# A change to a kernel

A Trainium2 kernel in Tile. Each change is traced through the code before it is run; then its result is given, and at the end why.

## The inputs

From the reference program:

~~~python
D_MODEL = 1024
BATCH = 1
SEQ = 256
DEPTH = 2
DEC_BATCH = 8
DEC_SEQ = 4
PAST_LEN = 2048
PAGE_SIZE = 128
SWA_HEADS = 8
SWA_KV_HEADS = 2
SWA_HEAD_DIM = 64
SWA_WINDOW = 128
ROPE_DIM = SWA_HEAD_DIM // 4
ROPE_THETA = 500000.0
LRU_WIDTH = 512
LRU_BLOCKS = 8
LRU_BLOCK_W = LRU_WIDTH // LRU_BLOCKS
LRU_CONV_W = 4
LRU_C = 8.0
GLA_HEADS = 4
GLA_DK = 64
GLA_DV = 128
GLA_RANK = 16
GLA_TAU = 16.0
GLA_CHUNK = 32
N_MEM = 256
MEM_HEADS = 4
MEM_HEAD_DIM = 128
D_FF = 2816
FFN_CONV_W = 3
EPS = 1e-6
NEG = -1e30
F32 = jnp.float32
SWA_Q = SWA_HEADS * SWA_HEAD_DIM
SWA_KV = SWA_KV_HEADS * SWA_HEAD_DIM
SWA_GROUP = SWA_HEADS // SWA_KV_HEADS
GLA_K = GLA_HEADS * GLA_DK
GLA_V = GLA_HEADS * GLA_DV
MEM_W = MEM_HEADS * MEM_HEAD_DIM
IN_SPLITS = (SWA_Q, SWA_KV, SWA_KV, LRU_WIDTH, LRU_WIDTH, GLA_K, GLA_K, GLA_V, GLA_V, GLA_RANK, D_MODEL, D_MODEL, D_MODEL)
IN_COLS = sum(IN_SPLITS)
kernel_name = 'hybrid_swa_rglru_gla_memxattn_convffn_step'
~~~

The reference program's inputs, by name, type and shape:

~~~text
x_prompt: float32 [1, 256, 1024]
x_sample: float32 [8, 4, 1024]
cache_swa_k: float32 [2, 8, 128, 2, 64]
cache_swa_v: float32 [2, 8, 128, 2, 64]
state_lru_h: float32 [2, 8, 512]
state_lru_conv: float32 [2, 8, 3, 512]
state_gla_s: float32 [2, 8, 4, 64, 128]
cache_mem_k: float32 [2, 8, 256, 4, 128]
cache_mem_v: float32 [2, 8, 256, 4, 128]
state_ffn_conv: float32 [2, 8, 2, 5632]
mem_prompt: float32 [1, 256, 1024]
norm_mix_g: float32 [2, 1024]
w_in: float32 [2, 1024, 6416]
swa_qn_g: float32 [2, 64]
swa_kn_g: float32 [2, 64]
swa_sink: float32 [2, 8]
lru_conv_w: float32 [2, 4, 512]
lru_conv_b: float32 [2, 512]
lru_wa: float32 [2, 8, 64, 64]
lru_ba: float32 [2, 512]
lru_wx: float32 [2, 8, 64, 64]
lru_bx: float32 [2, 512]
lru_lambda: float32 [2, 512]
gla_wa2: float32 [2, 16, 256]
gla_ba: float32 [2, 256]
gla_on_g: float32 [2, 128]
w_branch_a: float32 [2, 512, 1024]
w_branch_b: float32 [2, 512, 1024]
w_branch_c: float32 [2, 512, 1024]
w_out: float32 [2, 1024, 1024]
norm_x_g: float32 [2, 1024]
norm_mem_g: float32 [2, 1024]
x_wq: float32 [2, 1024, 512]
x_wk: float32 [2, 1024, 512]
x_wv: float32 [2, 1024, 512]
x_qn_g: float32 [2, 128]
x_kn_g: float32 [2, 128]
x_wo: float32 [2, 512, 1024]
norm_ffn_g: float32 [2, 1024]
ffn_w_up: float32 [2, 1024, 5632]
ffn_conv_w: float32 [2, 3, 5632]
ffn_conv_b: float32 [2, 5632]
ffn_w_down: float32 [2, 2816, 1024]
~~~

## The kernel

This version passes the check below. Parts that the changes do not touch are left out, as marked.

~~~python
from contextlib import ExitStack
import numpy as np
import concourse.bass as bass
import concourse.tile as tile
from concourse import mybir
from concourse._compat import with_exitstack
F32 = mybir.dt.float32
F32R = mybir.dt.float32r
I32 = mybir.dt.int32
AF = mybir.ActivationFunctionType
ALU = mybir.AluOpType
AX = mybir.AxisListType
P = 128
L = 2
D = 1024
KD = D // P
NP_ = 256
NB = 8
NS = 4
T = NP_ + NB * NS
TB = 96
EPS = 1e-6
NEG = -1e30
I_Q, I_K, I_V, I_XB, I_YB, I_QC, I_KC, I_VC, I_RC, I_G = 0, 4, 5, 6, 10, 14, 16, 18, 22, 26
N_IN = I_G + 24
FT = 22
C_GM, C_GX, C_GF, C_GMEM = 0, 8, 16, 24
C_QN, C_KN, C_SKP, C_SKS = 32, 33, 34, 42
C_LCW, C_LCB, C_LBA, C_LBX, C_LAM = 43, 59, 63, 67, 71
C_GBA, C_GON, C_XQN, C_XKN = 75, 77, 78, 79
C_FCW, C_FCB = 80, 212
C_QNP = 256
N_PRM = 257
FIRST = 5000
AHEAD = 600
RATE = [
    dict(swa=2, gla=2), dict(swa=4, gla=2), dict(swa=4, gla=2), dict(swa=4, gla=2), dict(swa=4, gla=2.5),
    dict(swa=4, gla=3, lru=3), dict(swa=4, gla=3, lru=3), dict(swa=4, gla=3, lru=3),
    dict(gla=3, lru=3), dict(gla=3, lru=4), dict(gla=4), dict(gla=4),
]
_CONST = dict(ident=P, one32=32, two32=32, ones=1, perm=P, sel=4 * P, rc=T, rs=T, m0=P, m1=2 * P, ms=132, mb=2 * NB, gm=P,
              gs=32, rst=T, kb=NB)
N_URGENT = P + 65
_OFF = {}
N_CONST = 0
for _k, _n in _CONST.items():
    _OFF[_k] = N_CONST
    N_CONST += _n
WL = 3 + NP_ + NB * 7
WO = WL - 3
WF = 2 + NP_ + NB * 6
WFO = WF - 2
@with_exitstack
def trunk(ctx: ExitStack, tc: tile.TileContext, a: dict):
    nc = tc.nc
    V, A, PE, G = nc.vector, nc.scalar, nc.tensor, nc.gpsimd
    cp = ctx.enter_context(tc.tile_pool(name="cp", bufs=1))
    wp = ctx.enter_context(tc.tile_pool(name="wp", bufs=4))
    sp = ctx.enter_context(tc.tile_pool(name="sp", bufs=15))
    kp = ctx.enter_context(tc.tile_pool(name="kp", bufs=5))
    gp = ctx.enter_context(tc.tile_pool(name="gp", bufs=8))
    tp = ctx.enter_context(tc.tile_pool(name="tp", bufs=3))
    mp = ctx.enter_context(tc.tile_pool(name="mp", bufs=2, space=bass.MemoryType.PSUM))
    ps_ = ctx.enter_context(tc.tile_pool(name="ps", bufs=4, space=bass.MemoryType.PSUM))
    uid, loads = [0], [0]
    def nm(s):
        uid[0] += 1
        return f"{s}{uid[0]}"
    def s5(dt=F32):
        return sp.tile([P, 4 * WL], dt, tag="s5", name=nm("s5"))
    def s5t(dt=F32):
        return s5(dt)[:, : 4 * T].rearrange("p (k t) -> p k t", t=T)
    def s5v(n, w, dt=F32):
        return s5(dt)[:, : n * w].rearrange("p (k t) -> p k t", t=w)
    def s4(n, w):
        return kp.tile([P, 1024], F32, tag="s4", name=nm("s4"))[:, : n * w].rearrange("p (k t) -> p k t", t=w)
    def sm(shape, tag, bufs=3, dt=F32):
        return tp.tile(shape, dt, tag=tag, bufs=bufs, name=nm(tag))
    def m1(n=T, dt=F32):
        return tp.tile([P, T], dt, tag="m1", bufs=8, name=nm("m1"))[:, :n]
    def g2(w):
        return gp.tile([P, 2, WF], F32, tag="g", name=nm("g")).rearrange("p k t -> p (k t)")[:, :w]
    def psm():
        return ps_.tile([P, 512], F32, tag="sm", name=nm("sm"))
    def pmm():
        return mp.tile([P, 2, 512], F32, tag="mm", name=nm("mm"))
    X = cp.tile([P, KD, T], F32, name="X")
    prm = cp.tile([P, L, N_PRM], F32, name="prm")
    cst = cp.tile([P, N_CONST], F32, name="cst")
    with tc.high_priority(FIRST):
        warm = cp.tile([P, 2], F32, name="warm")
        V.memset(warm, 0.0)
        A.activation(warm[:, 1:2], warm[:, 0:1], AF.Exp)
        nc.sync.dma_start(prm[:, 0, :KD], a["prm"][:, 0, :KD])
        nc.sync.dma_start(X[:, 0:2, :], a["x"][:, 0:2, :])
# ... lines 96 to 101 left out
    nc.sync.dma_start(prm[:, 1], a["prm"][:, 1])
    def cc(k, rows=P):
        return cst[0:rows, _OFF[k] : _OFF[k] + _CONST[k]]
    ident = cc("ident")
    ones = cc("ones")
    xh = cp.tile([P, KD, T], F32R, name="xh")
    xl = cp.tile([P, KD, T], F32R, name="xl")
    sp8 = cp.tile([P, L, 4], F32, name="sp8")
    rm = cp.tile([P, 2], F32, name="rm")
    rmb = cp.tile([P, NP_], F32, name="rmb")
    def weights(src, ahead=AHEAD):
        n = src.shape[1]
        loads[0] += 1
        with tc.high_priority(FIRST * 3 // 4 if loads[0] == 1 else ahead):
            st = wp.tile([P, 1024], F32, tag="wst", bufs=4, name=nm("wst"))
            hi = wp.tile([P, 1024], F32R, tag="whi", bufs=3, name=nm("whi"))
            lo = wp.tile([P, 1024], F32R, tag="wlo", bufs=3, name=nm("wlo"))
            nc.sync.dma_start(st[:, :n], src)
            A.copy(hi[:, :n], st[:, :n])
            V.tensor_sub(lo[:, :n], st[:, :n], hi[:, :n].bitcast(F32))
        return hi, lo
    pace = dict(rates={}, chains={}, credit={})
    def tick():
        for c, n in pace["rates"].items():
            if c in pace["chains"]:
                pace["credit"][c] = pace["credit"].get(c, 0.0) + n / 4
                while pace["credit"][c] >= 1:
                    pace["credit"][c] -= 1
                    pace["chains"][c].step(1)
    def mm3(out, wh, wl, bh, bl, first, last):
        PE.matmul(out, wh, bh, start=first, stop=False)
        PE.matmul(out, wh, bl, start=False, stop=False)
        PE.matmul(out, wl, bh, start=False, stop=last)
    def proj(out, src, nk, bh, bl):
        hi, lo = weights(src)
        for k in range(nk):
            w = slice(k * P, (k + 1) * P)
            mm3(out, hi[:, w], lo[:, w], bh(k), bl(k), k == 0, k == nk - 1)
            if k % 4 == 3:
                tick()
    def split(hi, lo, src):
        A.copy(hi, src)
        V.tensor_sub(lo, src, hi.bitcast(F32))
    def rsqrt(ss, shape, scale):
        n = int(np.prod(shape[1:]))
        def t_(tag):
            t = sm([P, 32], tag)[: shape[0], :n]
            return t if len(shape) == 2 else t.rearrange("p (a b) -> p a b", a=shape[1])
        v, y, t = t_("rv"), t_("ry"), t_("rt")
        V.tensor_scalar(v, ss, scale, EPS, ALU.mult, ALU.add)
        V.tensor_scalar(y.bitcast(I32), v.bitcast(I32), -0.5, 1597463007.0, ALU.mult, ALU.add)
        for _ in range(3):
            V.tensor_mul(t, y, y)
            V.scalar_tensor_tensor(t, t, -0.5, v, ALU.mult, ALU.mult)
            V.scalar_tensor_tensor(y, t, 1.5, y, ALU.add, ALU.mult)
        return y
    def flip(src, n, bw):
        pt = psm()
        for b in range(n):
            PE.transpose(pt[:bw, b * P : (b + 1) * P], src[:, b * bw : (b + 1) * bw], ident)
        return pt[:bw, : n * P].rearrange("p (b j g) -> p b j g", j=4, g=32)
    def norm_prep(l, col):
        pss = psm()
        for k in range(KD):
            g = prm[:, l, col + k : col + k + 1]
            A.activation(xh[:, k, :], X[:, k, :], AF.Copy, scale=g)
            V.scalar_tensor_tensor(xl[:, k, :], X[:, k, :], g, xh[:, k, :].bitcast(F32), ALU.mult, ALU.subtract)
        for k in range(KD):
            sq = m1()
            if loads[0]:
                A.activation(sq, X[:, k, :], AF.Square)
            else:
                G.tensor_mul(sq, X[:, k, :], X[:, k, :])
            q = 32 * (k % 4)
            PE.matmul(pss[q : q + 32, :T], cc("one32"), sq, start=(k < 4), stop=(k >= 4), skip_group_check=True)
        ss = m1()
        A.copy(ss, pss[:, :T])
        pt = flip(ss, 3, TB)
        sr = sm([P, 3], "sr")[:TB]
        V.tensor_reduce(sr, pt[:, :, :, 0], AX.X, ALU.add)
        r = rsqrt(sr, [TB, 3], 1.0 / D)
        pb = psm()
        for b in range(3):
            PE.transpose(pb[:, b * TB : (b + 1) * TB], r[:, b : b + 1].to_broadcast([TB, P]), ident[:TB, :TB])
        rbc = sm([P, T], "rbc", 2)
        A.copy(rbc, pb[:, :T])
        return rbc
    def bc(ap, n):
        return ap.unsqueeze(1).to_broadcast([ap.shape[0], n, ap.shape[1]])
    def head_norm(src, n, ng, scale, nt=T, bw=TB):
        sq = s5()[:, : n * nt].rearrange("p (j t) -> p j t", t=nt)
        A.activation(sq, src, AF.Square)
        pss = psm()
        for j in range(n):
            PE.matmul(pss[32 * j : 32 * j + 32, :nt], cc("one32") if ng == 1 else cc("two32"), sq[:, j], start=True,
                      stop=True, skip_group_check=True)
        yield
        ss = m1(nt)
        A.copy(ss[: 32 * n], pss[: 32 * n, :nt])
        nb = nt // bw
        pt = psm()
        for b in range(nb):
            PE.transpose(pt[:bw, b * P : b * P + 32 * n], ss[: 32 * n, b * bw : (b + 1) * bw], ident[: 32 * n, : 32 * n])
        yield
        cols = pt[:bw, : nb * P].rearrange("p (b j g) -> p b j g", j=4, g=32)[:, :, :n, :ng]
        v = sm([P, 32], "rc")[:bw, : nb * n * ng]
        V.tensor_copy(v.rearrange("p (b j g) -> p b j g", j=n, g=ng), cols)
        r = rsqrt(v, [bw, nb * n * ng], scale)
        yield
        return r
    def spread(r, n, j):
        pb = psm()
        for b in range(3):
            o = b * n + j
            PE.transpose(pb[:, b * TB : (b + 1) * TB], r[:, o : o + 1].to_broadcast([TB, P]), ident[:TB, :TB])
        return pb[:, :T]
    def spread2(r, n):
        pr = psm()
        for b in range(3):
            PE.transpose(pr[: 2 * n, b * TB : (b + 1) * TB], r[:, b * 2 * n : (b + 1) * 2 * n], ident[:TB, :TB])
        rows = m1()[: 2 * n]
        A.copy(rows, pr[: 2 * n, :T])
        def on_rows(j):
            pb = psm()
            PE.matmul(pb[:, :T], cc("sel", 2 * n)[:, j * P : (j + 1) * P], rows, start=True, stop=True)
            return pb[:, :T]
        return on_rows
    def sample(ap):
        return ap.rearrange("p (b s) -> p b s", s=NS)
    def diag(ap):
        return ap.rearrange("p h (b x) -> p h b x", x=36)[:, :, :, :NS]
    def derived():
        lam = prm[:, :, C_LAM : C_LAM + 4]
        e_ = sm([P, L, 4], "sl0", 1)
        d_ = sm([P, L, 4], "sl1", 1)
        q_ = sm([P, L, 4], "sl2", 1)
        A.activation(e_, lam, AF.Abs)
        A.activation(e_, e_, AF.Exp, scale=-1.0)
        V.tensor_scalar(d_, e_, 2.0, None, ALU.add)
        V.reciprocal(d_, d_)
        V.tensor_mul(d_, e_, d_)
        V.tensor_mul(q_, d_, d_)
        V.tensor_scalar(e_, q_, 1.0 / 17.0, None, ALU.mult)
        for n in (15, 13, 11, 9, 7, 5, 3):
            V.scalar_tensor_tensor(e_, e_, 1.0 / n, q_, ALU.add, ALU.mult)
        V.scalar_tensor_tensor(e_, e_, 1.0, d_, ALU.add, ALU.mult)
        V.tensor_scalar(d_, lam, -1.0, 0.0, ALU.mult, ALU.max)
        V.tensor_scalar(e_, e_, -16.0, None, ALU.mult)
        V.scalar_tensor_tensor(sp8, d_, -8.0, e_, ALU.mult, ALU.add)
    def swa(l, Q, KV):
        kf, vf = KV[:, 0, :], KV[:, 1, :]
        pv = psm()
        for b in range(2):
            PE.transpose(pv[:, b * P : (b + 1) * P], vf[:, b * P : (b + 1) * P], ident)
        PE.transpose(pv[:32, 2 * P : 3 * P], vf[:, NP_:T], ident)
        vt = m1(2 * P).rearrange("p (b d) -> p b d", d=P)
        vs = m1(P)[:32]
        A.copy(vt, pv[:, : 2 * P].rearrange("p (b d) -> p b d", d=P))
        A.copy(vs, pv[:32, 2 * P : 3 * P])
        sq = s5t()
        A.activation(sq, Q, AF.Square)
        pq = psm()
        for b in range(2):
            for j in range(4):
                o = b * 8 + j * 2
                PE.matmul(pq[:, o : o + 2], sq[:, j, b * P : (b + 1) * P], cc("two32")[:, :2], start=True, stop=True)
        sblk = m1(2 * P)
        G.memset(sblk, 0.0)
        sb5 = sblk.rearrange("p (b v j s) -> p b v j s", b=NB, v=2, j=4)
        for kv in range(2):
            rows = slice(kv * 64, kv * 64 + 64)
            G.tensor_copy(sb5[rows, :, kv, :, :], sq[rows, :, NP_:T].rearrange("p j (b s) -> p b j s", s=NS))
        for g in range(2):
            PE.matmul(pq[:, 16 + g : 17 + g], sblk[:, g * P : (g + 1) * P], ones, start=True, stop=True)
        rk = yield from head_norm(KV[:, 0:1, :], 1, 2, 1.0 / 64)
        k_rows = spread2(rk, 1)
        rq = rsqrt(pq[:, :18], [P, 18], 1.0 / 64)
        rqs = sm([P, 2], "rqs", 1)
        rqh = sm([P, 2, 2, 4], "rqh", 1)
        V.tensor_scalar(rqh, rq[:, :16].rearrange("p (b j v) -> p b v j", b=2, v=2), 0.125, None, ALU.mult)
        V.tensor_scalar(rqs, rq[:, 16:18], 0.125, None, ALU.mult)
        yield
        qc, qs_ = m1(), m1()
        V.tensor_scalar(qc, cc("rc"), prm[:, l, C_QN : C_QN + 1], None, ALU.mult)
        V.tensor_scalar(qs_, cc("rs"), prm[:, l, C_QNP : C_QNP + 1], None, ALU.mult)
        def rope(x, c, s):
            pr = psm()
            PE.matmul(pr[:, :T], cc("perm"), x, start=True, stop=True)
            t = m1()
            V.tensor_mul(t, pr[:, :T], s)
            V.tensor_mul(x, x, c)
            V.tensor_add(x, x, t)
        V.scalar_tensor_tensor(kf, kf, prm[:, l, C_KN : C_KN + 1], k_rows(0), ALU.mult, ALU.mult)
        rope(kf, cc("rc"), cc("rs"))
        yield
        for j in range(4):
            rope(Q[:, j, :], qc, qs_)
            yield
        oh, ol = s5t(F32R), s5t(F32R)
        for blk in range(2):
            nk = P * (blk + 1)
            qs = slice(blk * P, (blk + 1) * P)
            sink = prm[:, l, C_SKP : C_SKP + 8]
            mask = cc("m1") if blk else cc("m0")
            mx = sm([P, 8], "mx")
            den = sm([P, 8], "den")
            es = sm([P, 8], "es")
            pp = []
            for kv in range(2):
                rows = slice(kv * 64, kv * 64 + 64)
                pt = s5v(4, 2 * P)
                pp.append(pt)
                hb = 2 if blk else 4
                for j0 in range(0, 4, hb):
                    pscore = psm()
# ... lines 317 to 319 left out
                    for j in range(j0, j0 + hb):
                        sc = pscore[:, (j - j0) * nk : (j - j0 + 1) * nk]
                        V.tensor_tensor_reduce(out=pt[:, j, :nk], in0=sc, in1=mask,
                                               scale=rqh[:, blk, kv, j : j + 1], scalar=-3e38, op0=ALU.add,
                                               op1=ALU.max, accum_out=mx[:, kv * 4 + j : kv * 4 + j + 1])
                    yield
            V.tensor_tensor(mx, mx, sink, ALU.max)
            V.tensor_sub(es, sink, mx)
            V.tensor_scalar(mx, mx, -1.0, None, ALU.mult)
            A.activation(es, es, AF.Exp)
            for kv in range(2):
                for j in range(4):
                    h = kv * 4 + j
                    A.activation(pp[kv][:, j, :nk], pp[kv][:, j, :nk], AF.Exp, bias=mx[:, h : h + 1],
                                 accum_out=den[:, h : h + 1])
                yield
            V.tensor_add(den, den, es)
            V.reciprocal(den, den)
            po = psm()
            for kv in range(2):
# ... lines 340 to 343 left out
                ptt = s5v(2, 4 * P)
                for kb in range(blk + 1):
                    ptr = psm()
                    for j in range(4):
                        PE.transpose(ptr[:, j * P : (j + 1) * P], pp[kv][:, j, kb * P : (kb + 1) * P], ident)
                    if kb == 0:
                        A.copy(ptt[:, kb, :], ptr)
                    else:
                        V.tensor_copy(ptt[:, kb, :], ptr)
                    yield
                for kb in range(blk + 1):
                    PE.matmul(po[rows, :], vt[:, kb, rows], ptt[:, kb, :], start=(kb == 0), stop=(kb == blk))
                yield
            pov = po.rearrange("p (j t) -> p j t", t=P)
            A.copy(oh[:, :, qs], pov)
            V.tensor_sub(ol[:, :, qs], pov, oh[:, :, qs].bitcast(F32))
            yield
# ... lines 361 to 363 left out
        nc.sync.dma_start(vc, a["swav"][l])
        qblk = m1(2 * P)
        G.memset(qblk, 0.0)
        qblk = qblk.rearrange("p (b v j s) -> p b v j s", b=NB, v=2, j=4)
# ... lines 368 to 373 left out
        for b in range(NB):
            r = 32 * (b % 4)
            o = 132 * (b // 4)
            PE.matmul(pscore[r : r + 32, o : o + 132], qblk[:, b].rearrange("p v j s -> p (v j s)"), ks[:, b, :],
                      start=True, stop=True)
        pt = m1(264).rearrange("p (g k) -> p g k", k=132)
        mx = sm([P, 8], "mx")[:, :2]
        den = sm([P, 8], "den")[:, :2]
        es = sm([P, 8], "es")[:, :2]
        for g in range(2):
            V.tensor_tensor_reduce(out=pt[:, g, :], in0=pscore[:, g * 132 : g * 132 + 132], in1=cc("ms"),
                                   scale=rqs[:, g : g + 1], scalar=-3e38, op0=ALU.add, op1=ALU.max, accum_out=mx[:, g : g + 1])
        yield
        sink = prm[:, l, C_SKS : C_SKS + 1]
        V.tensor_scalar(mx, mx, sink, -1.0, ALU.max, ALU.mult)
        A.activation(es, mx, AF.Exp, bias=sink)
        for g in range(2):
            A.activation(pt[:, g, :], pt[:, g, :], AF.Exp, bias=mx[:, g : g + 1], accum_out=den[:, g : g + 1])
        yield
        V.tensor_add(den, den, es)
        V.reciprocal(den, den)
        for g in range(2):
            V.tensor_scalar(pt[:, g, :], pt[:, g, :], den[:, g : g + 1], None, ALU.mult)
        pn = sm([P, 2, NB, NS], "pn", 1)
        mb = cc("mb").rearrange("p (g b) -> p g b", b=NB)
        for g in range(2):
            V.tensor_mul(pn[:, g], pt[:, g, P : P + NS].unsqueeze(1).to_broadcast([P, NB, NS]),
                         mb[:, g].unsqueeze(2).to_broadcast([P, NB, NS]))
        ptr = psm()
        for g in range(2):
            PE.transpose(ptr[:, g * P : (g + 1) * P], pt[:, g, :P], ident)
            PE.transpose(ptr[:32, (2 + g) * P : (3 + g) * P], pn[:, g].rearrange("p b s -> p (b s)"), ident)
        yield
        ptt = m1(2 * P)
        ptn = m1(2 * P)[:32]
        A.copy(ptt, ptr[:, : 2 * P])
        V.tensor_copy(ptn, ptr[:32, 2 * P : 4 * P])
        po = psm()
        PE.matmul(po[:, : 2 * P], vs, ptn, start=True, stop=False, skip_group_check=True)
        for b in range(NB):
            PE.matmul(po[:, b * 32 : b * 32 + 32], vc[:, b, :], ptt[:, b * 32 : b * 32 + 32], start=False, stop=True,
                      skip_group_check=True)
        yield
        os = m1(P).rearrange("p (j t) -> p j t", j=4)
        pov = po[:, : 2 * P].rearrange("p (b v j s) -> p v j b s", v=2, j=4, s=NS)
        for kv in range(2):
            rows = slice(kv * 64, kv * 64 + 64)
            A.copy(os[rows].rearrange("p j (b s) -> p j b s", s=NS), pov[rows, kv])
        split(oh[:, :, NP_:T], ol[:, :, NP_:T], os)
        G.dma_start(a["o_kp"][l], kf[:, P:NP_])
# ... lines 424 to 438 left out
        def s5w():
            return s5v(4, WL)[:, :, :WO]
# ... lines 441 to 464 left out
        A.activation(u, u, AF.Sqrt, scale=-1.0)
# ... lines 466 to 472 left out
        hs = hw[:, :, :WO]
# ... lines 474 to 489 left out
    def gla(l, got):
# ... lines 491 to 506 left out
            V.tensor_tensor_scan(cum, cc("rst"), zc[:, t], 0.0, ALU.mult, ALU.add)
# ... lines 508 to 629 left out
        for b in range(0, NB, 2):
            s0 = g2(512).rearrange("p (b h d) -> p b h d", b=2, h=2)
            nc.sync.dma_start(s0, a["glas"][l, :, b : b + 2])
            for i in range(2):
                for h in range(4):
                    PE.matmul(po[32 * h : 32 * h + 32, :P], qg[:, h, 32 * (b + i) : 32 * (b + i) + 32], s0[:, i, h // 2],
                              start=False, stop=(b + i == NB - 1), skip_group_check=True)
            klm = g2(512).rearrange("p (i d) -> p i d", i=2)
            for i in range(2):
                V.tensor_scalar(klm[:, i], kls, cc("kb")[:, b + i : b + i + 1], None, ALU.mult)
            pk = psm()
            for i in range(2):
# ... lines 642 to 645 left out
            for i in range(2):
                for hp in range(2):
                    V.scalar_tensor_tensor(s0[:, i, hp], s0[:, i, hp], elast[:, hp, 8 + b + i : 9 + b + i],
                                           pk[:, (i * 2 + hp) * P : (i * 2 + hp + 1) * P], ALU.mult, ALU.add)
            G.dma_start(a["o_gs"][l, :, b : b + 2], s0)
            yield
        os = m1(P)
        A.copy(os, po[:, :P])
        ptr = psm()
        PE.transpose(ptr[:, :P], os, ident)
        A.copy(o[:, :, NP_:T], ptr[:, :P].rearrange("p (h t) -> p h t", t=32))
        yield
        r = yield from head_norm(o, 4, 1, 1.0 / P)
# ... lines 659 to 670 left out
    def mem_load(l):
        mh = [s5v(4, NP_, F32R), s5v(4, NP_, F32R)]
        ml = [s5v(4, NP_, F32R), s5v(4, NP_, F32R)]
        pss = psm() if l == 0 else None
        for b in range(2):
            with tc.high_priority(AHEAD):
                raw = wp.tile([P, KD, P], F32, tag="wst", bufs=4, name=nm("raw"))
                nc.sync.dma_start(raw, a["mem"][b])
            bs = slice(b * P, (b + 1) * P)
            for k in range(KD):
                g = prm[:, l, C_GMEM + k : C_GMEM + k + 1]
                hi = mh[k // 4][:, k % 4, bs]
                A.activation(hi, raw[:, k], AF.Copy, scale=g)
                V.scalar_tensor_tensor(ml[k // 4][:, k % 4, bs], raw[:, k], g, hi.bitcast(F32), ALU.mult, ALU.subtract)
            if l == 0:
                sq = s5v(KD, P)
                A.activation(sq, raw, AF.Square)
                for k in range(KD):
                    q = 32 * (k % 4)
                    PE.matmul(pss[q : q + 32, bs], cc("one32"), sq[:, k], start=(k < 4 and b == 0), stop=(k >= 4),
                              skip_group_check=True)
        if l == 0:
            ss = m1(NP_)
            A.copy(ss, pss[:, :NP_])
            pt = flip(ss, 2, P)
            sr = sm([P, 3], "sr")[:, :2]
            V.tensor_reduce(sr, pt[:, :, :, 0], AX.X, ALU.add)
            V.tensor_copy(rm, rsqrt(sr, [P, 2], 1.0 / D))
            pb = psm()
            for b in range(2):
                PE.transpose(pb[:, b * P : (b + 1) * P], rm[:, b : b + 1].to_broadcast([P, P]), ident)
            A.copy(rmb, pb[:, :NP_])
        return mh, ml
    def mem_k(l, mh, ml):
        km = s5v(4, NP_)
        for h in (0, 2):
            pm = pmm()
            for i in range(2):
                proj(pm[:, i, :NP_], a["wk"][l, h + i], KD, lambda k: mh[k // 4][:, k % 4], lambda k: ml[k // 4][:, k % 4])
            with tc.high_priority(AHEAD):
                V.tensor_mul(km[:, h : h + 2], pm[:, :, :NP_], bc(rmb, 2))
        return km
    def mem_k_norm(l, km):
        r = run(head_norm(km, 4, 1, 1.0 / P, NP_, P))
        for h in (0, 2):
            pb = psm()
            for i in range(2):
                for b in range(2):
                    PE.transpose(pb[:, i * NP_ + b * P : i * NP_ + b * P + P],
                                 r[:, b * 4 + h + i : b * 4 + h + i + 1].to_broadcast([P, P]), ident)
            V.scalar_tensor_tensor(km[:, h : h + 2], km[:, h : h + 2], prm[:, l, C_XKN : C_XKN + 1],
                                   pb.rearrange("p (h t) -> p h t", t=NP_), ALU.mult, ALU.mult)
        G.dma_start(a["o_mk"][l], km)
# ... lines 724 to 742 left out
                k0, nk_all = 0, sum(nks)
                for src, nk in zip(srcs(m + i), nks):
                    hi, lo = weights(src)
                    for k in range(nk):
                        todo.append((i, k0 + k, hi[:, k * P : (k + 1) * P], lo[:, k * P : (k + 1) * P]))
                    k0 += nk
            if m == 0 and nk_all == KD:
                todo.sort(key=lambda t: t[1] // 4)
            for i, k, hi, lo in todo:
                mm3(pm[:, i, :T], hi, lo, bh(k), bl(k), k == 0, k == nk_all - 1)
            with tc.high_priority(AHEAD):
                V.tensor_add(X[:, m : m + 2], X[:, m : m + 2], pm[:, :, :T])
            if out is not None:
                nc.sync.dma_start(out[:, m : m + 2], X[:, m : m + 2])
    def load_kc(l, b):
        kc = s4(4, NP_) if b < 5 else s5v(4, NP_)
        nc.sync.dma_start(kc, a["mk"][l, b])
        return kc
    def load_vc(l, b, new):
        if new is g2:
            vc = [g2(512), g2(512)]
        else:
            t = s4(2, 512)
            vc = [t[:, 0], t[:, 1]]
        for m in range(2):
            nc.sync.dma_start(vc[m], a["mv"][l, b, :, m])
        return vc
    def cross(l, mh, ml, kcs, vcs):
        rbc = norm_prep(l, C_GX)
        km = mem_k(l, mh, ml)
        mem_k_norm(l, km)
        Q, sq, qp = s5t(), s5t(), s5t()
        G.memset(qp, 0.0)
        sqs = m1(P)
        for h in (0, 2):
            pm = pmm()
            for i in range(2):
                proj(pm[:, i, :T], a["wq"][l, h + i], KD, lambda k: xh[:, k, :], lambda k: xl[:, k, :])
            hs = slice(h, h + 2)
            with tc.high_priority(AHEAD):
                V.tensor_mul(Q[:, hs], pm[:, :, :T], bc(rbc, 2))
            A.activation(sq[:, hs], Q[:, hs], AF.Square)
            A.activation(Q[:, hs], Q[:, hs], AF.Copy, scale=prm[:, l, C_XQN : C_XQN + 1])
            G.tensor_copy(sqs.rearrange("p (h t) -> p h t", h=4)[:, hs], sq[:, hs, NP_:T])
            G.tensor_copy(diag(qp)[:, hs], Q[:, hs, NP_:T].rearrange("p h (b s) -> p h b s", s=NS))
        pq = psm()
        for b in range(2):
            for h in range(4):
                PE.matmul(pq[:, b * 4 + h : b * 4 + h + 1], sq[:, h, b * P : (b + 1) * P], ones, start=True, stop=True)
        PE.matmul(pq[:, 8:9], sqs, ones, start=True, stop=True)
        A.activation(warm[:, 1:2], sq[:, 3, :1], AF.Exp, scale=0.0)
        r = rsqrt(pq[:, :9], [P, 9], 1.0 / P)
        rq = sm([P, 9], "rq9", 1)
        V.tensor_scalar(rq, r, P ** -0.5, None, ALU.mult)
        vm = s5v(2, 512)
        mem_v(l, 0, vm, psm(), mh, ml)
        pst, pmv = psm(), psm()
        for b in range(NB):
            for h in range(4):
                PE.matmul(pst[32 * h : 32 * h + 32, :NP_], qp[:, h, 32 * b : 32 * b + 32], kcs[b][:, h], start=(b == 0),
                          stop=(b == NB - 1), skip_group_check=True)
        vcs = vcs + [load_vc(l, b, s4) for b in range(4, NB)]
        ptt = [s5v(4, NP_), s5v(4, NP_)]
        pts, nmx, den = [], [], []
        def scores(b):
            ts = slice(b * P, (b + 1) * P)
            pt = s5v(4, NP_)
            mx = sm([P, 8], "mx")[:, :4]
            dn = sm([P, 8], "den")[:, :4]
            pts.append(pt)
            den.append(dn)
            pm = pmm()
            for h in range(4):
                PE.matmul(pm[:, h // 2, (h % 2) * NP_ : (h % 2 + 1) * NP_], Q[:, h, ts], km[:, h], start=True, stop=True)
            ps3 = pm.rearrange("p i (h t) -> p (i h) t", t=NP_)
            f = rq[:, 4 * b : 4 * b + 4]
            for h in (0, 2):
                V.tensor_reduce(mx[:, h : h + 2], ps3[:, h : h + 2], AX.X, ALU.max, negate=True)
            V.tensor_mul(mx, mx, f)
            for h in range(4):
                A.activation(pt[:, h], ps3[:, h], AF.Exp, bias=mx[:, h : h + 1], scale=f[:, h : h + 1],
                             accum_out=dn[:, h : h + 1])
        def flips(b):
            ts = slice(b * P, (b + 1) * P)
            pt, dn = pts[b], den[b]
            V.reciprocal(dn, dn)
            for h in range(4):
                V.tensor_scalar(pt[:, h], pt[:, h], dn[:, h : h + 1], None, ALU.mult)
            for m in range(2):
                ptr = psm()
                for h in range(4):
                    PE.transpose(ptr[:, h * P : (h + 1) * P], pt[:, h, m * P : (m + 1) * P], ident)
                dst = ptt[m][:, :, ts]
                src = ptr.rearrange("p (h t) -> p h t", t=P)
                if m:
                    V.tensor_copy(dst, src)
                else:
                    A.copy(dst, src)
        pss = m1(2 * P)
        mx1 = sm([P, 8], "mx")[:, :1]
        dn1 = sm([P, 8], "den")[:, :1]
        V.tensor_reduce(mx1, pst[:, :NP_], AX.X, ALU.max, negate=True)
        V.tensor_mul(mx1, mx1, rq[:, 8:9])
        A.activation(pss, pst[:, :NP_], AF.Exp, bias=mx1, scale=rq[:, 8:9], accum_out=dn1)
        scores(0)
        V.reciprocal(dn1, dn1)
        V.tensor_scalar(pss, pss, dn1, None, ALU.mult)
        scores(1)
        ptr = psm()
        pp = [s5t(), s5t()]
        for m in range(2):
            G.memset(pp[m], 0.0)
            PE.transpose(ptr[:, m * P : (m + 1) * P], pss[:, m * P : (m + 1) * P], ident)
        for m in range(2):
            V.tensor_copy(diag(pp[m]), ptr[:, m * P : (m + 1) * P].rearrange("p (h b s) -> p h b s", b=NB, s=NS))
# ... lines 858 to 863 left out
        for b in range(NB):
            vcb = vcs[b]
            for m in range(2):
                for h in range(4):
                    PE.matmul(po[32 * h : 32 * h + 32, :P], pp[m][:, h, 32 * b : 32 * b + 32],
                              vcb[m][:, h * P : (h + 1) * P], start=(b == 0 and m == 0), stop=(b == NB - 1 and m == 1),
                              skip_group_check=True)
        os = m1(P)
        A.copy(os, po[:, :P])
        ptr = psm()
        PE.transpose(ptr[:, :P], os, ident)
# ... lines 875 to 883 left out
        for m in range(0, KD, 2):
            hi, lo = weights(a["wo"][l, m // 2], 0 if m == 2 else AHEAD)
            pm = pmm()
            for i in range(2):
# ... lines 888 to 892 left out
    def ffn(l):
        rbc = norm_prep(l, C_GF)
        fhist = s5()[:, : 4 * FT * NB].rearrange("p (f b s) -> p f b s", b=NB, s=2)
        fout = s5()[:, : 2 * FT * (2 + 2 * NB)].rearrange("p (f b) -> p f b", b=2 + 2 * NB)
        nc.sync.dma_start(fhist, a["fconv"][l])
        hh = [s5t(F32R) for _ in range(6)]
        hl = [s5t(F32R) for _ in range(6)]
        for c in range(FT):
# ... lines 901 to 903 left out
            u = gp.tile([P, 2, WF], F32, tag="g", name=nm("u"))
# ... lines 905 to 913 left out
            y = gp.tile([P, 2, WF], F32, tag="g", name=nm("y"))
            for i in range(2):
                f = 2 * c + i
                w = [prm[:, l, C_FCW + f * 3 + j : C_FCW + f * 3 + j + 1] for j in range(3)]
                A.activation(y[:, i, :WFO], u[:, i, 2:], AF.Identity, scale=w[2], bias=prm[:, l, C_FCB + f : C_FCB + f + 1])
                for j in (1, 0):
                    V.scalar_tensor_tensor(y[:, i, :WFO], u[:, i, j : j + WFO], w[j], y[:, i, :WFO], ALU.mult, ALU.add)
            A.activation(y[:, 0, :WFO], y[:, 0, :WFO], AF.Silu)
            h = m1()
            ys = y[:, :, 2 + NP_ :].rearrange("p k (b s) -> p k b s", s=6)
            G.tensor_mul(h[:, :NP_], y[:, 0, :NP_], y[:, 1, :NP_])
# ... lines 925 to 927 left out
        residual(lambda m: [a["down"][l, m][:, : 8 * P], a["down"][l, m][:, 8 * P : 16 * P], a["down"][l, m][:, 16 * P :]],
                 (8, 8, 6), lambda k: hh[k // 4][:, k % 4], lambda k: hl[k // 4][:, k % 4],
                 a["o_x"] if l == L - 1 else None)
    def run(gen):
        while True:
            try:
                next(gen)
            except StopIteration as e:
                return e.value
    class Chain:
        def __init__(self, gen):
            self.gen, self.out, self.done = gen, None, False
        def step(self, n):
            for _ in range(n):
                if self.done:
                    return
                try:
                    next(self.gen)
                except StopIteration as e:
                    self.out, self.done = e.value, True
        def finish(self):
            while not self.done:
                self.step(1)
            return self.out
    def mixers(l):
        rbc = norm_prep(l, C_GM)
        chains, got = {}, {}
        def win(i, n):
            pm = pmm()
            for j in range(n):
                proj(pm[:, j, :T], a["win"][l, i + j], KD, lambda k: xh[:, k, :], lambda k: xl[:, k, :])
            return pm
        def plain(i, n, dst):
            pm = win(i, n)
            with tc.high_priority(AHEAD):
                V.tensor_mul(dst, pm[:, :n, :T], bc(rbc, n))
        pace["chains"] = chains
        pace["credit"] = {}
        def rate(i):
            pace["rates"] = RATE[i]
        Q, KV = s5t(), s5t()
# ... lines 969 to 974 left out
        pm = psm()
        wac = m1(2 * P).rearrange("p (k m) -> p k m", k=KD)
        nc.sync.dma_start(wac, a["wac"][l])
        V.tensor_mul(wac, wac, prm[:, l, C_GM : C_GM + KD].unsqueeze(2).to_broadcast([P, KD, 32]))
        for k in range(KD):
            q = 32 * (k % 4)
            PE.matmul(pm[q : q + 32, :T], wac[:, k], X[:, k, :], start=(k < 4), stop=(k >= 4), skip_group_check=True)
        ac = m1()
        V.tensor_mul(ac, pm[:, :T], rbc)
        got["ac"] = ac
# ... lines 985 to 999 left out
        rate(4)
        hist = sm([P, 4, NB, 3], "lhist", 1)
        nc.sync.dma_start(hist, a["lconv"][l])
        xb = s5().rearrange("p (k t) -> p k t", t=WL)
        xbs = xb[:, :, 3 + NP_ :].rearrange("p k (b s) -> p k b s", s=7)
        G.memset(xb[:, :, 0:3], 0.0)
# ... lines 1006 to 1024 left out
        def gate(x, r):
            rate(r)
            for m in range(0, KD, 2):
                pm = win(I_G + (m // 2) * 6 + x * 2, 2)
                g = gp.tile([P, 2, WF], F32, tag="g", name=nm("g"))[:, :, :T]
                with tc.high_priority(AHEAD):
                    V.tensor_mul(g, pm[:, :, :T], bc(rbc, 2))
                A.activation(g, g, AF.Sigmoid)
                gates[x, m] = g
        bh = [s5t(F32R), s5t(F32R)]
        bl = [s5t(F32R), s5t(F32R)]
        def branch(x, r):
            oh, ol = chains[("swa", "lru", "gla")[x]].finish()
            rate(r)
            for m in range(0, KD, 2):
# ... lines 1040 to 1049 left out
                if x:
                    V.tensor_add(acc[m], acc[m], g)
                else:
                    acc[m] = g
                if x == 2:
# ... lines 1055 to 1064 left out
        kcs = [load_kc(l, b) for b in range(NB)]
        vcs = [load_vc(l, b, g2) for b in range(4)]
        residual(lambda m: [a["wout"][l, m]], (KD,), lambda k: bh[k // 4][:, k % 4], lambda k: bl[k // 4][:, k % 4])
        return mh, ml, kcs, vcs
# ... lines 1069 to 1071 left out
_OUTS = dict(
# ... lines 1073 to 1076 left out
def _constants():
    c = np.zeros((P, N_CONST), np.float32)
    def put(k, x):
        x = np.asarray(x, np.float32)
        c[: x.shape[0], _OFF[k] : _OFF[k] + _CONST[k]] = x
    inv = np.float32(500000.0) ** (-np.arange(8, dtype=np.float32) * np.float32(2.0) / np.float32(16))
    pos = np.concatenate([np.arange(NP_), np.tile(2048 + np.arange(NS), NB)]).astype(np.float32)
    ang = (inv[:, None].astype(np.float32) * pos[None, :]).astype(np.float32)
    rc, rs = np.ones((P, T)), np.zeros((P, T))
    pm = np.zeros((P, P))
    for v in (0, 64):
        rc[v : v + 8], rc[v + 8 : v + 16] = np.cos(ang), np.cos(ang)
        rs[v : v + 8], rs[v + 8 : v + 16] = -np.sin(ang), np.sin(ang)
        for d in range(8):
            pm[v + d + 8, v + d] = 1
            pm[v + d, v + d + 8] = 1
    put("rc", rc)
    put("rs", rs)
    put("perm", pm)
    put("ident", np.eye(P))
    b2 = np.zeros((P, 32))
    b2[:64, 0] = 1
    b2[64:, 1] = 1
    put("two32", b2)
    put("one32", np.ones((P, 32)))
    put("ones", np.ones((P, 1)))
    i, j = np.arange(P)[:, None], np.arange(2 * P)[None, :]
    put("m0", np.where(j[:, :P] <= i, 0.0, NEG))
    rel = i + P - j
    put("m1", np.where((rel >= 0) & (rel <= P), 0.0, NEG))
    s, j = (np.arange(P) % NS)[:, None], np.arange(132)[None, :]
    rel = s + P - j
    put("ms", np.where((rel >= 0) & (rel <= P), 0.0, NEG))
    p = np.arange(P)[:, None, None]
    b, g = np.arange(NB)[None, None, :], np.arange(2)[None, :, None]
    put("mb", (b == g * 4 + p // 32).reshape(P, 2 * NB))
    s, t = np.arange(P)[:, None], np.arange(P)[None, :]
    put("gm", (s // 32 == t // 32) & (s <= t))
    s, t = s[:32], t[:, :32]
    put("gs", (s // 4 == t // 4) & (s <= t))
    rst = np.ones((1, T))
    rst[0, 0:NP_:32] = 0
    rst[0, NP_:T:NS] = 0
    put("rst", np.repeat(rst, P, 0))
    put("kb", np.arange(32)[:, None] // NS == np.arange(NB)[None, :])
    r, cidx = np.arange(8)[:, None, None], np.arange(P)[None, None, :]
    put("sel", (r == 2 * np.arange(4)[None, :, None] + cidx // 64).reshape(8, 4 * P))
    return c
def _tiles(w, ck):
    l, k, n = w.shape
    return w.reshape(l, k // P, P, n // ck, ck).transpose(0, 3, 2, 1, 4).reshape(l, n // ck, P, k // P * ck)
def _cols(x):
    return x.reshape(L, -1, P).transpose(2, 0, 1)
def _lay(i):
    d = {}
    x = np.concatenate([i["x_prompt"].reshape(NP_, D), i["x_sample"].reshape(NB * NS, D)], 0)
    d["x"] = x.reshape(T, KD, P).transpose(2, 1, 0)
    d["mem"] = i["mem_prompt"].reshape(2, P, KD, P).transpose(0, 3, 2, 1)
    d["cst"] = _constants()
    prm = np.zeros((P, L, N_PRM), np.float32)
    def put(c, x):
        prm[:, :, c : c + x.shape[2]] = x
    put(C_GM, _cols(i["norm_mix_g"]))
    put(C_GX, _cols(i["norm_x_g"]))
    put(C_GF, _cols(i["norm_ffn_g"]))
    put(C_GMEM, _cols(i["norm_mem_g"]))
    put(C_QN, _cols(np.tile(i["swa_qn_g"], (1, 2))))
    qp = i["swa_qn_g"]
    put(C_QNP, _cols(np.tile(np.concatenate([qp[:, 8:16], qp[:, :8], qp[:, 16:]], 1), (1, 2))))
    put(C_KN, _cols(np.tile(i["swa_kn_g"], (1, 2))))
    put(C_SKP, np.tile(i["swa_sink"][None], (P, 1, 1)))
    put(C_SKS, np.tile(np.repeat(i["swa_sink"], NS, axis=1), (1, 4)).T[:, :, None])
    put(C_LCW, i["lru_conv_w"].reshape(L, 4, 4, P).transpose(3, 0, 2, 1).reshape(P, L, 16))
    put(C_LCB, _cols(i["lru_conv_b"]))
    put(C_LBA, _cols(i["lru_ba"]))
    put(C_LBX, _cols(i["lru_bx"]))
    put(C_LAM, _cols(i["lru_lambda"]))
    put(C_GBA, _cols(i["gla_ba"]))
# ... lines 1155 to 1162 left out
    cut = np.cumsum([512, 128, 128, 512, 512, 256, 256, 512, 512, 16, D, D])
    q, k, v, xb, yb, qc, kc, vc, rc, ac, ga, gb, gc = np.split(w, cut, axis=2)
    def perm(z, axis):
        s = z.shape
        z = z.reshape(s[:axis] + (2, 4, 64) + s[axis + 1 :])
        return np.swapaxes(z, axis, axis + 1).reshape(s)
    ac = np.concatenate([ac, np.zeros((L, D, 16), np.float32)], axis=2)
    d["wac"] = _tiles(ac, 32).reshape(L, P, KD, 32)
    gates = np.stack([g.reshape(L, D, 4, 2 * P) for g in (ga, gb, gc)], axis=3).reshape(L, D, 3 * D)
    w = np.concatenate([perm(q, 2), k, v, xb, yb, qc, kc, vc, rc, gates], axis=2)
    d["win"] = _tiles(w, P)
    br = np.stack([_tiles(z, 256) for z in (perm(i["w_branch_a"], 1), i["w_branch_b"], i["w_branch_c"])], 1)
# ... lines 1175 to 1201 left out
def _unlay(r):
    x = r["o_x"].transpose(2, 1, 0).reshape(T, D)
    yp, ys = x[:NP_].reshape(1, NP_, D), x[NP_:].reshape(NB, NS, D)
    kp = r["o_kp"].transpose(0, 2, 1).reshape(L, 1, P, 2, 64)
# ... lines 1206 to 1212 left out
    gp = r["o_gp"].transpose(0, 2, 1, 3).reshape(L, 1, 4, 64, P)
    gs = r["o_gs"].transpose(0, 2, 3, 1, 4).reshape(L, NB, 4, 64, P)
    mk = r["o_mk"].transpose(0, 3, 2, 1).reshape(L, 1, NP_, 4, P)
    mv = r["o_mv"].transpose(0, 2, 1, 3).reshape(L, 1, NP_, 4, P)
    fc = r["o_fc"].reshape(L, P, FT, 2, 2 + 2 * NB).transpose(0, 4, 3, 2, 1).reshape(L, 2 + 2 * NB, 2 * FT * P)
    fp, fs = fc[:, None, :2], fc[:, 2:].reshape(L, NB, 2, 2 * FT * P)
    out = (yp, ys, kp, vp, lhp, lcp, gp, mk, mv, fp, ks, vs, lhs, lcs, gs, fs)
    return tuple(np.ascontiguousarray(z) for z in out)
def kernel(**inputs):
# ... lines 1222 to 1226 left out
    for k, v in arrays.items():
        aps[k] = nc.dram_tensor(f"in_{k}", v.shape, mybir.dt.from_np(v.dtype), kind="ExternalInput").ap()
    for k, s in _OUTS.items():
        aps[k] = nc.dram_tensor(k, s, F32, kind="ExternalOutput").ap()
# ... lines 1231 to 1235 left out
~~~

## The check

Each version is built for the chip and then run in the instruction-level simulator with its race detector on. The run must end, and the outputs must be finite and agree with the reference within bounds. A version can fail by a data race, a semaphore race, a deadlock, NaN or inf, wrong values, a read of memory that it has not written, or a refusal by the build. The simulator fills memory that was never written with NaN and refuses most reads of bytes that still belong to an earlier tile. Tile gives a tile its slot at its first write; tiles of one tag take their slots in the order in which the code first writes them, while other ready work may be reordered; a deadlock over slots is found when the kernel is built. The race detector takes semaphore waits and drains, with what follows from them, as order. Queue order serves between TensorE's matmuls and transposes, except in the row-tile case below; on another engine it does not order a compute instruction's write after an earlier compute instruction's read, whatever the distance. It also counts as data races, when nothing orders them, two engines on one PSUM bank and 32-partition quadrant, reads included; two matmuls from different row tiles of one tiling mode into one bank and quadrant; and two Pool instructions in which different Q7 cores both read or both write the same 16 partitions, the cores being counted from each operand's start partition. A wait on an engine's compute instruction covers its earlier compute instructions. Most reads of SBUF or PSUM bytes last written under another tensor's name are refused, padding included.

## Change 1, to the kernel above

~~~diff
--- before.py
+++ after.py
@@ -39,7 +39,7 @@
     dict(gla=3, lru=3), dict(gla=3, lru=4), dict(gla=4), dict(gla=4),
 ]
 _CONST = dict(ident=P, one32=32, two32=32, ones=1, perm=P, sel=4 * P, rc=T, rs=T, m0=P, m1=2 * P, ms=132, mb=2 * NB, gm=P,
-              gs=32, rst=T, kb=NB)
+              gs=32, rst=T, kb=NB, dg=32)
 N_URGENT = P + 65
 _OFF = {}
 N_CONST = 0
@@ -166,14 +166,11 @@
             g = prm[:, l, col + k : col + k + 1]
             A.activation(xh[:, k, :], X[:, k, :], AF.Copy, scale=g)
             V.scalar_tensor_tensor(xl[:, k, :], X[:, k, :], g, xh[:, k, :].bitcast(F32), ALU.mult, ALU.subtract)
-        for k in range(KD):
-            sq = m1()
-            if loads[0]:
-                A.activation(sq, X[:, k, :], AF.Square)
-            else:
-                G.tensor_mul(sq, X[:, k, :], X[:, k, :])
-            q = 32 * (k % 4)
-            PE.matmul(pss[q : q + 32, :T], cc("one32"), sq, start=(k < 4), stop=(k >= 4), skip_group_check=True)
+        for k in range(0, KD, 2):
+            sq = s5()[:, : 2 * T]
+            A.activation(sq, X[:, k : k + 2, :], AF.Square)
+            G.tensor_add(sq[:, :T], sq[:, :T], sq[:, T:])
+            PE.matmul(pss[16 * k : 16 * k + 32, :T], cc("one32"), sq[:, :T], start=True, stop=True, skip_group_check=True)
         ss = m1()
         A.copy(ss, pss[:, :T])
         pt = flip(ss, 3, TB)
@@ -261,21 +258,26 @@
         sq = s5t()
         A.activation(sq, Q, AF.Square)
         pq = psm()
-        for b in range(2):
-            for j in range(4):
-                o = b * 8 + j * 2
-                PE.matmul(pq[:, o : o + 2], sq[:, j, b * P : (b + 1) * P], cc("two32")[:, :2], start=True, stop=True)
+        for j in range(4):
+            PE.matmul(pq[32 * j : 32 * j + 32, :NP_], cc("two32"), sq[:, j, :NP_], start=True, stop=True, skip_group_check=True)
+        ss = m1(NP_)
+        A.copy(ss, pq[:, :NP_])
         sblk = m1(2 * P)
         G.memset(sblk, 0.0)
         sb5 = sblk.rearrange("p (b v j s) -> p b v j s", b=NB, v=2, j=4)
         for kv in range(2):
             rows = slice(kv * 64, kv * 64 + 64)
             G.tensor_copy(sb5[rows, :, kv, :, :], sq[rows, :, NP_:T].rearrange("p j (b s) -> p b j s", s=NS))
+        pq = flip(ss, 2, P)
+        pg = psm()
+        rv = sm([P, 32], "rc")[:, :18]
+        V.tensor_copy(rv[:, :16].rearrange("p (b j v) -> p b j v", b=2, j=4), pq[:, :, :, :2])
         for g in range(2):
-            PE.matmul(pq[:, 16 + g : 17 + g], sblk[:, g * P : (g + 1) * P], ones, start=True, stop=True)
+            PE.matmul(pg[:, g : 1 + g], sblk[:, g * P : (g + 1) * P], ones, start=True, stop=True)
+        V.tensor_copy(rv[:, 16:18], pg[:, :2])
         rk = yield from head_norm(KV[:, 0:1, :], 1, 2, 1.0 / 64)
         k_rows = spread2(rk, 1)
-        rq = rsqrt(pq[:, :18], [P, 18], 1.0 / 64)
+        rq = rsqrt(rv, [P, 18], 1.0 / 64)
         rqs = sm([P, 2], "rqs", 1)
         rqh = sm([P, 2, 2, 4], "rqh", 1)
         V.tensor_scalar(rqh, rq[:, :16].rearrange("p (b j v) -> p b v j", b=2, v=2), 0.125, None, ALU.mult)
@@ -773,7 +775,6 @@
         mem_k_norm(l, km)
         Q, sq, qp = s5t(), s5t(), s5t()
         G.memset(qp, 0.0)
-        sqs = m1(P)
         for h in (0, 2):
             pm = pmm()
             for i in range(2):
@@ -783,15 +784,19 @@
                 V.tensor_mul(Q[:, hs], pm[:, :, :T], bc(rbc, 2))
             A.activation(sq[:, hs], Q[:, hs], AF.Square)
             A.activation(Q[:, hs], Q[:, hs], AF.Copy, scale=prm[:, l, C_XQN : C_XQN + 1])
-            G.tensor_copy(sqs.rearrange("p (h t) -> p h t", h=4)[:, hs], sq[:, hs, NP_:T])
             G.tensor_copy(diag(qp)[:, hs], Q[:, hs, NP_:T].rearrange("p h (b s) -> p h b s", s=NS))
-        pq = psm()
-        for b in range(2):
-            for h in range(4):
-                PE.matmul(pq[:, b * 4 + h : b * 4 + h + 1], sq[:, h, b * P : (b + 1) * P], ones, start=True, stop=True)
-        PE.matmul(pq[:, 8:9], sqs, ones, start=True, stop=True)
-        A.activation(warm[:, 1:2], sq[:, 3, :1], AF.Exp, scale=0.0)
-        r = rsqrt(pq[:, :9], [P, 9], 1.0 / P)
+        pss = psm()
+        for h in range(4):
+            PE.matmul(pss[32 * h : 32 * h + 32, :T], cc("one32"), sq[:, h], start=True, stop=True, skip_group_check=True)
+        ss, sqs = m1(), sm([P, 32], "rv")
+        A.copy(ss, pss[:, :T])
+        A.activation(warm[:, 1:2], ss[:, :1], AF.Exp, scale=0.0)
+        v = sm([P, 32], "rc")[:, :9]
+        pt = flip(ss, 2, P)
+        V.tensor_copy(v[:, :8].rearrange("p (b j) -> p b j", b=2), pt[:, :, :, 0])
+        V.tensor_tensor_reduce(out=sqs, in0=ss[:, NP_:T], in1=cc("dg"), scale=1.0, scalar=0.0, op0=ALU.mult, op1=ALU.add,
+                               accum_out=v[:, 8:9])
+        r = rsqrt(v, [P, 9], 1.0 / P)
         rq = sm([P, 9], "rq9", 1)
         V.tensor_scalar(rq, r, P ** -0.5, None, ALU.mult)
         vm = s5v(2, 512)
@@ -1118,6 +1123,7 @@
     rst[0, 0:NP_:32] = 0
     rst[0, NP_:T:NS] = 0
     put("rst", np.repeat(rst, P, 0))
+    put("dg", np.arange(P)[:, None] % 32 == np.arange(32)[None, :])
     put("kb", np.arange(32)[:, None] // NS == np.arange(NB)[None, :])
     r, cidx = np.arange(8)[:, None, None], np.arange(P)[None, None, :]
     put("sel", (r == 2 * np.arange(4)[None, :, None] + cidx // 64).reshape(8, 4 * P))
~~~

### Trace

1. The diff in order.
 - `_CONST` gains `dg=32` at its end, so `N_CONST` rises from 2397 to 2429 and `cst` grows by 128 bytes per partition.
 - `norm_prep`: eight `m1` squares become four `s5` tiles of two k each, with a Pool add and one matmul per quadrant.
 - `swa`: the prompt query sums go to four quadrants of `pq`, then `ss` (`m1`), `flip`, and `rv` (tag `rc`). The sample sums go to a new bank `pg`.
 - `cross`: `sqs` leaves `m1` for tag `rv`. The sums go through `pss`, `ss`, `flip`, `v` (tag `rc`) and a masked reduce against `dg`.
 - `_constants`: `put("dg", ...)`.

2. The constant. `np.arange(P)[:, None] % 32 == np.arange(32)[None, :]` is [128, 32] and `put` casts it to float32. It sits after `kb`, so earlier offsets stand. `N_URGENT = P + 65` is 193 = ident 128 + one32 32 + two32 32 + ones 1, still a correct cut. The load of the rest of `cst` is among the left-out lines 96 to 101. `d["cst"] = _constants()` carries the new width.

3. Space. Visible big terms in bytes: s5 15·5040 = 75600, s4 20480, g 19584, weights 40960, m1 9216, rbc 2304, X/xh/xl 27648, prm 2056, cst 9716, rmb 1024; together 208588. Visible small tags add about 2.8 KB, giving roughly 211.3 KB against the about 208 KiB (about 213 KB) that the Trainium skill's SBUF page leaves usable. Tags in the left-out gla and lru lines are unseen, so the total cannot be formed. Growth is 128 bytes and no new tag or buffer count appears. A small risk stays open.

4. `norm_prep` arithmetic. k = 0: `sq` is 576 columns of a 1260-column tile, filled by Square of `X[:, 0:2, :]`; Pool adds columns 288..575 onto 0..287; the matmul writes `pss[0:32, :288]`. k = 2 writes 32:64, k = 6 writes 96:128. Each quadrant holds two k, all eight are covered, and `V.tensor_reduce(sr, pt[:, :, :, 0], ...)` sums the four quadrants. Before, quadrant q held k and k+4; the total is the same. Each quadrant gets a single `start=True` matmul, so no open group can be cleared by another.

5. Operand shapes there. Is `A.activation(sq, X[:, k : k + 2, :], ...)` legal with a 2-D output and a 3-D input? Both have 576 elements per partition, and two rows of X are contiguous. The hardware takes steps and counts on each operand separately. Whether the builder wants equal shapes is not shown, and the printed kernel usually rearranges to match. This stays a residual doubt, not a finding.

6. The Pool add is in place, element by element, with all operands starting at partition 0: each core reads and writes its own 16 partitions, in SBUF only. ACT to Pool to PE are tile dependencies, which Tile turns into semaphores.

7. Can four extra `s5` tiles deadlock? At the start of layer 1, `hh` and `hl` hold 12 and `fhist`, `fout` at most 2, so one slot of 15 is free. The first `sq` takes it and is released by its matmul, which needs only X, Pool and `one32`. Later ones wait for that or for `residual` to release. No residual instruction waits on an `sq`. In `cross`, `mh`/`ml` hold 4, `kcs` b = 5..7 hold 3, and `bh`/`bl` 4 until the residual ends: 11, leaving four. In `ffn` the `sq` tiles precede the 14 long-lived ones and are gone by then. No cycle appears.

8. `swa` layout. Matmul j gives row 32j the sum over partitions 0..63 and row 32j+1 that over 64..127; `b2` is zero in columns 2..31, so all 128 rows are written before `A.copy(ss, pq[:, :NP_])`. `flip(ss, 2, P)` returns pt[t, b, j, g] = ss[32j+g, 128b+t]. The copy of `pq[:, :, :, :2]` to `(b j v)` puts it in column 8b+2j+v. First: b=0, j=0, v=0 in column 0; middle: b=1, j=0, v=1 in 9; last: 15. The old `o = b * 8 + j * 2` agrees, as does the `rqh` rearrange.

9. `pg[:, g : 1 + g]` for g = 0, 1 holds two single-matmul groups in one bank. The second start clears bits, not data, per the Trainium skill's PSUM page, so column 0 survives. Copies fill `rv` columns 16 and 17, so `rsqrt(rv, [P, 18], ...)` reads only written bytes.

10. Slots in `swa`. `pq` frees at `A.copy`, the flip tile and `pg` at DVE copies; none waits on a later PSUM tile, and the old long-lived `pq` is gone. `rv` holds one of three `rc` slots across `head_norm`'s yields; that routine's own `v` frees at the first instruction of its `rsqrt`, so two slots keep turning. `ss` takes an extra `m1` slot but frees after its transposes, which need nothing later.

11. `cross`. Each `one32` matmul fills rows 32h..32h+31 with head h's sums over 288 tokens. `pt[:, :, :, 0]` is [128, 2, 4], stored at column 4b+h, which `f = rq[:, 4 * b : 4 * b + 4]` expects. For samples, partition 32h+t selects column t through `dg`, giving head h's sum for sample t in column 8, the same partition order as the old `sqs` matmul and as `pst`.

12. The reduce. With `scale` at 1.0 the form here is in0 op0 in1, then op1 from `scalar`. With 1.0, mult, 0.0, add, it is a masked sum. `sqs` is written in full and never read; its slot in tag `rv` comes before `rsqrt`'s own and frees at once. `v` has columns 0..7 and 8 all written. `ss` is read by ACT (`warm`), PE and DVE only after its copy.

13. The removed `sqs` Pool copies leave `diag(qp)` with its own dependencies on `Q`. `warm` now reads `ss`, after all the squares. No printed later line uses `pq` or the old `sqs`; lines 858 to 863 and 875 to 883 are unseen.

14. Forecast. No certain fault was found. The riskiest new access is the paired Square into a flat `sq` slice, closed on count by 2·288 = 576; the values close through `pt[:, :, :, 0]`. Remaining risk is a build refusal on shape or on the tight SBUF. A pass is expected.

Verdict before the run: it passes the check (chance of passing: 81 in 100).

### Result

The version passed the check.

## Why change 1 passed

A near version deadlocked:

~~~text
DeadlockException: Deadlock detected!
Tile s4567_3813 (needed by I-3814, InstDMACopy from kernel.py::770) is waiting for a slot of tag 's4' of pool 'kp' (bufs=5); all of that tag's slots are held by s4449_3043, s4450_3045, s4451_3047, s4452_3049, s4453_3051.
Tile g494_3340 (needed by I-3341, InstActivation from kernel.py::171) is waiting for a slot of tag 'g' of pool 'gp' (bufs=8); all of that tag's slots are held by g457_3059, g458_3060, g459_3063, g460_3064, g461_3067, g462_3068, g463_3071, g464_3072.
[cut]
~~~

From that version to this one:

~~~diff
--- before.py
+++ after.py
@@ -168,5 +168,5 @@
             V.scalar_tensor_tensor(xl[:, k, :], X[:, k, :], g, xh[:, k, :].bitcast(F32), ALU.mult, ALU.subtract)
         for k in range(0, KD, 2):
-            sq = g2(2 * T)
+            sq = s5()[:, : 2 * T]
             A.activation(sq, X[:, k : k + 2, :], AF.Square)
             G.tensor_add(sq[:, :T], sq[:, :T], sq[:, T:])
~~~

The place that could break is `norm_prep(l, C_GX)` at the head of `cross`. `norm_prep` also runs in `mixers` and `ffn`, but here the scratch tile for the paired Square is written when many pool slots are already held by tiles whose last readers come later in the same function.

The rule comes from the message and the code: a new tile needs a slot of its tag, and a slot is freed only after the last access to its holder.

In the near version, `sq = g2(2 * T)` took tag `g`, with 8 slots. `vcs = [load_vc(l, b, g2) for b in range(4)]` writes two `g2(512)` tiles for each of four b, which is 8. The message lists the holders as g457 to g464. Their readers are the `po` matmuls over `vcb[m]`, and those need Q, hence `xh` and `rbc`, which come out of `norm_prep`. The Activation I-3341 is the Square that waits for g494, so the wait is circular.

The `s4` wait follows from it: `load_vc(l, b, s4)` wants a slot of the five `kcs` tiles, whose `pst` matmuls also need Q.

`sq = s5()[:, : 2 * T]` removes the cycle. Of 15 slots, the printed lines there show `mh`/`ml` with 4 and `kcs` for b = 5 to 7 with 3. `bh`/`bl` with 4 end with the residual.

On a chip. No chip run of this version is shown, and a pass in the simulator leaves that open.

The trace in hindsight. The forecast was right. Step 7 decided it: it counted the `s5` holders in `cross` as 4 + 3 + 4 = 11, leaving four, and saw that each `sq` is freed by its own matmul. It never looked at tag `g`, but this version does not use that tag for `sq`. The pass settles step 5's doubt about a flat output against a 3-D input, and step 3's doubt about space, which rested on unseen lru and gla tags. Step 13 left lines 858 to 863 and 875 to 883 unseen; the pass covers them in the simulator only.

To carry over. When a change moves a scratch tile to a pool tag, count the slots held at each call site of that helper, prefetched tiles included, and check that the holders whose last readers depend on the scratch tile's result leave it a slot.
